# A change to a kernel

A Trainium2 kernel in raw Bass. Each change is traced through the code before it is run; then its result is given, and at the end why.

## The inputs

From the reference program:

~~~python
D_MODEL = 1024
BATCH = 1
SEQ = 512
DEPTH = 2
N_MIXERS = 3
ROPE_THETA = 500000.0
NORM_EPS = 1e-6
BLOCK = 128
NEG_INF = -1e30
SWA_HEADS = 16
SWA_KV_HEADS = 4
SWA_HEAD_DIM = D_MODEL // SWA_HEADS
SWA_GROUP = SWA_HEADS // SWA_KV_HEADS
SWA_WINDOW = 128
SWA_ROT = SWA_HEAD_DIM // 4
RWKV_HEAD_DIM = 64
RWKV_HEADS = D_MODEL // RWKV_HEAD_DIM
RWKV_DECAY_LORA = 64
RWKV_A_LORA = 64
RWKV_GATE_LORA = 160
RWKV_GN_EPS = 64e-5
MLA_HEADS = 16
MLA_NOPE = 64
MLA_ROPE = 32
MLA_V = 64
MLA_Q_LORA = 384
MLA_KV_LORA = 256
FFN_DIM = 2816
CONV_WIDTH = 3
F32 = jnp.float32
DEPTH_2 = 1
N_MEM = 256
A_HEADS = 4
A_HEAD_DIM = 64
A_V_DIM = 2 * A_HEAD_DIM
B_GROUPS = ((128, 1), (512, 4), (2048, 16))
B_HEADS_PER_GROUP = 4
B_HEAD_DIM = 128
C_HEADS = 4
C_HEAD_DIM = 128
N_BRANCHES = 3
BRANCH_WIDTH = 512
D_FF = -(-8 * D_MODEL // (3 * 256)) * 256
Q_BLOCK = 128
EPS = 1e-6
ALIBI_MAX_BIAS = 8.0
A_QK_COLS = A_HEADS * 2 * A_HEAD_DIM
A_V_COLS = A_HEADS * A_V_DIM
D_IN = sum(IN_SIZES)
def setup_inputs(seed=0):
    out = dict(first_inputs(seed))
    for name, value in second_inputs(seed + 1).items():
        if name != "x":
            out[name + "_2"] = value
    return out
def setup_inputs(seed=0):
    import zlib
    import numpy as np
    out = dict(_drawn_inputs(seed))
    spreads = {}
    factors = {'swa_q_gain': 6.419,
     'swa_k_gain': 5.587,
     'swa_sinks': 8.0,
     'rwkv_w1': 4.434,
     'rwkv_w2': 4.402,
     'rwkv_lnx_b': 7.229,
     'norm_mix_2': 4.928,
     'b_gate_2': 8.0,
     'a_q_norm_2': 8.0,
     'a_k_norm_2': 8.0,
     'a_lambda_q2_2': 44.368,
     'a_lambda_k2_2': 200.0,
     'a_subln_2': 29.43,
     'b_q_norm_2': 8.0,
     'b_k_norm_2': 8.0,
     'mem_norm_2': 8.0,
     'c_q_norm_2': 8.0,
     'c_k_norm_2': 8.0,
     'norm_ffn_2': 5.373}
    for name, (base, spread) in spreads.items():
        noise = np.random.default_rng([zlib.crc32(name.encode()), seed]).standard_normal(out[name].shape)
        drawn = base * np.exp(spread * noise) if base else spread * noise
        out[name] = __import__('jax').numpy.asarray(drawn.astype(out[name].dtype))
    for name, factor in factors.items():
        out[name] = (out[name] * factor).astype(out[name].dtype)
    return out
~~~

## The kernel

This version passes the check below. Parts that the changes do not touch are left out, as marked.

~~~python
import math
from contextlib import ExitStack
import numpy as np
import concourse.bass as bass
from concourse import mybir
F32 = mybir.dt.float32
F32R = mybir.dt.float32r
ALU = mybir.AluOpType
ACT = mybir.ActivationFunctionType
AX = mybir.AxisListType
P = 128
T = 512
D = 1024
KT = D // P
TT = T // P
FFN = 2816
FT = FFN // P
N_MEM = 256
# ... lines 19 to 23 left out
C = 64
NC = T // C
# ... lines 26 to 76 left out
    before, upto = [], []
# ... lines 78 to 81 left out
    after = [np.where(half_ == q, i > t, i < t) for q in range(2)]
# ... lines 83 to 93 left out
    col = np.arange(896)[None, :]
# ... lines 95 to 105 left out
CONST_SIZE = [sum(CONST_W[n] for n in s) for s in CONST_SETS]
# ... lines 107 to 112 left out
    def inc(self, ins, name):
        assert self.names[self.n % len(self.names)] == name, (name, self.names[self.n % len(self.names)])
        ins.then_inc(self.sem, 1)
        self.n += 1
    def wait(self, eng, j, name):
        eng.wait_ge(self.sem, j * len(self.names) + self.index[name] + 1)
# ... lines 119 to 121 left out
def build(nc, ctx, x_in, mem_in, w_in, vec_in, row_in, const_in, small_in, x_spill, out):
# ... lines 123 to 127 left out
    TOTAL = 53168
    start = -(-nc.sbuf_base // 64) * 64
    arena = nc.alloc_sbuf_tensor_at("arena", [P, TOTAL], F32, offset=start)
# ... lines 131 to 136 left out
    def at(off, *dims):
        n = int(np.prod(dims))
        assert off + n <= TOTAL, off + n
        v = arena[:, off:off + n]
        if len(dims) == 1:
            return v
        if len(dims) == 2:
            return v.rearrange("p (a b) -> p a b", a=dims[0])
        return v.rearrange("p (a b c) -> p a b c", a=dims[0], b=dims[1])
# ... lines 146 to 169 left out
        off = 0
# ... lines 171 to 175 left out
    def kview(buf, which, name):
        o, w = const(which, name)
        return buf[:, o:o + w]
    ident, ones, blk = (kview(kc, 0, n) for n in ("ident", "ones", "blk"))
    half = kview(kc, 0, "half")
    def vcol(name, i=0):
        return vec[:, VEC[name] + i:VEC[name] + i + 1]
    banks = ctx.enter_context(nc.psum_tensor("banks", [P, 8 * 512], F32))
# ... lines 184 to 199 left out
    off = 0
# ... lines 201 to 205 left out
    for name, kts in [("swa_k", KT)] * 2 + [("swa_q", KT)] * 8 + [(swapped.get(n, n), k) for n, k in tile_table()[12:]]:
        off = stored[name].pop(0)
# ... lines 208 to 212 left out
        for _, n in cut(kts):
# ... lines 214 to 235 left out
        before = [u for u in range(max(0, t - 2 * LIN_BANKS), t) if bank_index(u) == bank_index(t)]
# ... lines 237 to 261 left out
    def unit_list():
        out_ = []
        def add(ph, **k):
# ... lines 265 to 279 left out
    NBUF = 8
# ... lines 281 to 283 left out
    M = Mem()
    M.nsq = at(NORM, 2, 512)
    M.nacc, M.nrs = at(NORM + 1024, 512), at(NORM + 1536, 512)
    o = BASE + 2 * KT * T
    M.score = at(o, NBUF, 512); o += NBUF * 512
    M.q = at(o, KT, T); o += KT * T
    M.k = at(o, 4, T); o += 4 * T
    M.v = at(o, TT, 256); o += TT * 256
    M.turned = at(o, 4, 512); o += 4 * 512
    kp_swa = at(o, CONST_SIZE[1]); o += CONST_SIZE[1]
    M.o = pair(o, KT, T)
    M.pts = at(o, 2, 512); o += 1024
    SWA_SQ_AT = o
    M.sq = at(o, 2, 512); o += 1024
    M.rs = at(o, 2, 512); o += 1024
    M.u = at(o, 2, 512); o += 1024
    M.qn = at(o, 2, 512); o += 1024
    M.t1 = at(o, 2, 512); o += 1024
    M.pm = at(o, 2, 512); o += 1024
    M.sq_high, M.sq_low = ([nc.alloc_sbuf_tensor_at(f"swa_squares_{part}{i}", [P, T], F32R, offset=start + 4 * (a + T * i))[:, :]
                            for i in range(2)] for part, a in (("high", o), ("low", SWA_SQ_AT)))
    o += 1024
    M.blk_r = nc.alloc_sbuf_tensor_at("swa_blk_rounded", [P, P], F32R, offset=start + 4 * o)[:, :]
# ... lines 307 to 443 left out
    SG = {}
# ... lines 445 to 474 left out
    R = Mem()
    R.k = at(XAT, KT, T)
    PADDED = at(o, KT, T + 2)
    R.h = PADDED[:, :, 1:T + 1]; R.xx = at(o + KT * (T + 2), KT, T)
    o += 2 * KT * T + 2 * KT
    RAT = o
    R.r = at(o, KT, T); o += KT * T
    R.v = at(o, TT, D); o += TT * D
    W1H = o
    R.w1h = at(o, T); o += T
    R.a1h = at(o, T); o += T
    R.g1h = at(o, 2, T); o += 2 * T
# ... lines 487 to 492 stand in the diff
    R.w2 = [at(o + 2 * P * i, 2, P) for i in range(2)]
    o += 4 * P
    kp_rw = at(o, CONST_SIZE[2]); o += CONST_SIZE[2]
# ... lines 496 to 500 left out
    R.AR, R.BK = [], []
    for i in range(2):
# ... lines 503 to 509 stand in the diff
    R.NM = at(o, 2, 3, P); o += 768
    R.P2 = at(o, 2, 2, P); o += 512
    R.P4 = at(o, 2, 2, P); o += 512
    R.X = at(o, 2, C); o += P
# ... lines 514 to 520 stand in the diff
    R.m8, R.v8 = at(o, 8), at(o + 8, 8); o += 16
# ... lines 522 to 525 left out
    R.g2 = [g2_slot] * (KT - 1) + [at(TMP + 512 * 11, 2, P)]
    R.z = [[nc.alloc_sbuf_tensor_at(f"z_{part}{j}", [P, T], F32R, offset=start + 4 * (a + j * T))[:, :]
            for part, a in (("high", CORE), ("low", RAT))] for j in range(KT)]
# ... lines 529 to 540 left out
    BON_PE, BON_DVE, BON_ACT = ["sum"], ["rkk"], ["bon"]
    GATE_PE, GATE_DVE = ["gate"], ["z"]
# ... lines 543 to 553 stand in the diff
                (("pre_pe", PRE_PE), ("pre_act", PRE_ACT), ("pre_dve", PRE_DVE), ("pre_pool", PRE_POOL),
                 ("bonus_pe", BON_PE), ("bonus_dve", BON_DVE), ("gate_pe", GATE_PE), ("gate_dve", GATE_DVE),
# ... lines 556 to 562 stand in the diff
    R.h_low = [nc.alloc_sbuf_tensor_at(f"lora_low{i}", [P, T], F32R, offset=start + 4 * (W1H + i * T))[:, :] for i in range(2)]
    R.w2_high = [slot_low[:, 2 * P * i:2 * P * i + 2 * P].rearrange("p (a b) -> p a b", a=2) for i in range(2)]
    R.w2_low = [nc.alloc_sbuf_tensor_at(f"w2_low{i}", [P, 2 * P], F32R, offset=start + 4 * (BASE + 2 * P * i))[:, :]
                .rearrange("p (a b) -> p a b", a=2) for i in range(2)]
# ... lines 567 to 570 left out
    R.ga_high, R.ga_low = rounded("gate_hidden_high", GATE_AT, T), rounded("gate_hidden_low", W1H + 2 * T, T)
    R.gb = rounded("gate_hidden_rest", W1H + 3 * T, T)
    R.g2_high = [rounded(f"g2_high{i}", GATE_AT + T + 2 * P * i, 2 * P).rearrange("p (a b) -> p a b", a=2) for i in range(2)]
    g2_lows = [rounded("g2_low", G2_AT, P), rounded("g2_low_last", TMP + 512 * 11, P)]
    R.g2_low = [g2_lows[0]] * (KT - 1) + [g2_lows[1]]
# ... lines 576 to 578 left out
    w2_high, w2_low = sem("w2_high"), sem("w2_low")
# ... lines 580 to 587 stand in the diff
        return d, ch, 2 * ch + p
    w2_full = [sem(f"w2_full{i}") for i in range(2)]
# ... lines 590 to 596 stand in the diff
        def lora(j, n, bank, part=None):
            d = int(n[2])
            src, i = (R.w1h, 0) if n[:2] == "sw" else (R.a1h, 1)
# ... lines 600 to 616 left out
        def gate(j, bank, part=None):
# ... lines 618 to 628 left out
        def turn_y(j, n, bank):
            od.wait(pe, j, "bp" if n == "bt" else "yn")
            for t in range(TT):
                src = R.bp[:, t * P:(t + 1) * P] if n == "bt" else R.Y[j % 2][0][:, t, :, :].rearrange("p a b -> p (a b)")
                mm = pe.transpose(bank[:, t * P:(t + 1) * P], src, ident)
            op.inc(mm, n)
        def side(i, place):
# ... lines 636 to 658 left out
            elif at_ == (2, "masks") and j >= 2:
                if more:
                    ra.wait(pe, j + 1, "sa1")
                else:
                    od.wait(pe, j - 2, "y")
# ... lines 664 to 666 left out
            elif at_ == (2, "merge 2"):
                if j >= 2:
                    td.wait(pe, j - 2, "z")
                else:
                    ra.wait(pe, j + 1, "sa1")
                bonus(j, bank)
            elif at_ == (3, "masks") and j:
                ba.wait(pe, j, "bon")
                turn_y(j - 1, "bt", bank)
# ... lines 676 to 770 stand in the diff
                dc.wait(pe, st - 1, "S")
                ac.wait(pe, st - 1, "Y")
            for k in range(2):
                for p in range(2):
                    d, ch, n = lane(c, q, p)
# ... lines 776 to 778 left out
            pc.inc(mm, "R")
        def values(it, c, q, p, h):
# ... lines 781 to 787 stand in the diff
                    mm = pe.matmul(PP[0][hf(p), C * h:C * h + C], R.U[it % 2][hf(p), h, q, :], R.X[hf(p), h, :],
                                   start=True, stop=True)
# ... lines 790 to 796 stand in the diff
            ac.wait(pe, st, "SA")
            if c < TT - 1 or q == 0:
# ... lines 799 to 805 stand in the diff
            pc.inc(mm, "Y")
        def state_sum(it, q, d):
            c, g = it % TT, d ^ q
# ... lines 809 to 813 left out
        def second_state(it, q):
            if it % TT < TT - 1 or q == 0:
                ps.wait(pe, 2 * it + q, "S0")
                ps.inc(state_sum(it, q, 1), "S")
        eye = kview(kp_rw, 2, "eye64")
# ... lines 819 to 832 left out
        for i, (name, _) in enumerate(VARIANTS):
# ... lines 834 to 844 left out
        for t in tiles_of["rw_g1"]:
# ... lines 846 to 880 stand in the diff
                gate(KT - 1, psum[3])
# ... lines 882 to 900 stand in the diff
# ... lines 901 to 907 left out
    def act_rwkv(act, link, copy_tiles):
# ... lines 909 to 916 left out
        def kept(kt):
# ... lines 918 to 920 left out
            act.activation(R.stmp[:, (SG["xv"][0] + kt) % 2, :], R.h[:, kt, :], ACT.Identity, bias=ZB, scale=omv[:, kt:kt + 1]) \
               .then_inc(kept_ready, 1)
# ... lines 923 to 929 stand in the diff
# ... lines 930 to 933 left out
        def norm_k(j):
            rd.wait(act, j, "mx")
            link(act.activation(rn, rn, ACT.Ln, bias=ZB, scale=2.0 ** 40))
            ra.inc(act.activation(rn, rn, ACT.Exp, bias=LNB, scale=-0.5), "rn")
        def sigmoid(j, n, bank):
            d = int(n[2])
            dst, bias = (sw, "w0") if n[:2] == "sw" else (sa, "a0")
            rp.wait(act, j, n)
# ... lines 942 to 966 left out
        def factor(j, n):
            if n == "F":
                ra.inc(act.activation(R.F[j % 2], R.E.rearrange("p d n -> p (d n)"), ACT.Exp, bias=ZB, scale=-KAPPA), n)
                return
            d = int(n[2])
            inc, exc = G[d], sw[d]
            s = -KAPPA if d == 0 else KAPPA
            rd.wait(act, j, f"G{d}")
            if n[:2] == "er":
                i = act.activation(er[d], inc if d == 0 else exc, ACT.Exp, bias=ZB, scale=s)
            elif n[:2] == "ea":
                i = act.activation(ea[d], exc if d == 0 else inc, ACT.Exp, bias=ZB, scale=s)
            else:
                i = act.activation(ei[d], inc if d == 0 else exc, ACT.Exp, bias=ZB, scale=-s)
            ra.inc(i, n)
        def rstd(j):
            od.wait(act, j, "var")
            link(act.activation(R.v8, R.v8, ACT.Ln, bias=GNEPS, scale=1.0 / 64))
            oa.inc(act.activation(R.v8, R.v8, ACT.Exp, bias=ZB, scale=-0.5), "rstd")
        def shifted_bonus(j, bank):
# ... lines 987 to 993 stand in the diff
                od.wait(act, j - 2, "bp")
            ba.inc(act.activation(R.bon[j % 2], PP[1][:, 0:8], ACT.Copy), "bon")
# ... lines 996 to 1000 left out
        for i, (name, _) in enumerate(VARIANTS):
# ... lines 1002 to 1040 left out
        for i in range(ITERS + 1):
# ... lines 1042 to 1050 stand in the diff
            def outputs(q):
                it = i - 1
                pc.wait(act, 2 * it + q, "Y")
                for p in range(2):
# ... lines 1055 to 1089 stand in the diff
                    if c == 1:
                        rd.wait(act, j, "AR1")
                        rg.wait(act, j, "BK1")
# ... lines 1093 to 1099 left out
                if c == 3 and j:
# ... lines 1101 to 1108 stand in the diff
                    sigmoid(j + 1, "sw1", PP[1])
                if c == 2 and more:
                    factor(j + 1, "er0")
                if c == 3 and more:
                    factor(j + 1, "F")
# ... lines 1114 to 1121 stand in the diff
                    keep_bonus(j)
# ... lines 1123 to 1138 left out
            if off and c == 0 and j == KT - 1:
                rp.wait(act, KT - 1, "sa1")
                split_high(act, late_piece)
        rstd(KT - 1)
        shifted_bonus(KT - 1, psum[7])
# ... lines 1144 to 1150 stand in the diff
        def load_g2(j):
            pool.dma_start(R.g2[j][:, 0, :], small_in[:, 2 * D + j * P:2 * D + (j + 1) * P]).then_inc(g2_full, 16)
# ... lines 1153 to 1155 left out
        eye = kview(kp_rw, 2, "eye64")
        pl = linker(pool, sem("pool_core"))
        def k_a(j, d):
            ra.wait(pool, j, f"sa{d}")
            rd.wait(pool, j, "kkn")
            if j:
                bd.wait(pool, j - 1, "rkk")
# ... lines 1163 to 1173 left out
        for name, _ in VARIANTS[:4]:
# ... lines 1175 to 1194 left out
        def second_low(j):
            flat = lambda v: v.rearrange("p a b -> p (a b)")
            pool.wait_ge(w2_high, j)
            pool.tensor_tensor(flat(R.w2_low[j % 2]), flat(R.w2[j % 2]), flat(R.w2_high[j % 2]).bitcast(F32), ALU.subtract) \
                .then_inc(w2_low, 1)
# ... lines 1200 to 1206 stand in the diff
                pool.wait_ge(gate_high, 4)
                pool.tensor_tensor(R.ga_low, R.g1h[:, 0, :], R.ga_high.bitcast(F32), ALU.subtract).then_inc(gate_low, 1)
        def gate_weights_low(j):
# ... lines 1210 to 1212 left out
            pool.tensor_tensor(rest, R.g2[j][64:96, 1, :], rest.bitcast(F32), ALU.subtract).then_inc(g2_low, 1)
            pool.wait_ge(g2_low, j + 1)
        for i in range(ITERS):
            j, c = i // TT, i % TT
            more = j + 1 < KT
# ... lines 1218 to 1227 stand in the diff
                hidden_low(0)
# ... lines 1229 to 1232 left out
            if c == 0 and j == KT - 1:
                rd.wait(pool, j, "AR1")
                load_back()
            if c == 0 and j >= 3:
                tp.wait(pool, j - 3, "gate")
                load_g2(j - 2)
            if c == 3 and j == KT - 1:
                tp.wait(pool, j - 2, "gate")
# ... lines 1241 to 1264 left out
    def dve_rwkv(dve, link, move_values):
# ... lines 1266 to 1278 left out
        for i, (name, mu) in enumerate(VARIANTS):
            for kt in range(KT):
                n_ = KT * i + kt
                to = R.stmp[:, (SG["xv"][0] + n_) % 2, :]
# ... lines 1283 to 1291 left out
                else:
# ... lines 1293 to 1295 left out
                    dve.scalar_tensor_tensor(to, s[:, kt, :], vcol("mu", 8 * mu + kt), h[:, kt, :],
                                             ALU.mult, ALU.add).then_inc(xv_ready, 1)
# ... lines 1298 to 1300 left out
                moved.update({(2, 4): KT - 2, (3, 1): KT - 1})
# ... lines 1302 to 1315 stand in the diff
        def kk(j):
            ra.wait(dve, j, "rn")
            if j:
                rg.wait(dve, j - 1, "kd1")
            rd.inc(dve.scalar_tensor_tensor(kkn, R.k[:, j, :], vcol("k_k", j), rn, ALU.mult, ALU.mult), "kkn")
        def decay_sums(j, d, part=slice(0, T)):
            ra.wait(dve, j, f"sw{d}")
            rd.wait(dve, j, "kkn")
            if j:
                rg.wait(dve, j - 1, "BK1")
                ra.wait(dve, j - 1, "F")
            link(dve.tensor_tensor_scan(G[d][:, part], reset[:, part], sw[d][:, part], 0.0, ALU.mult, ALU.add))
        def chunk_sums(j, d):
# ... lines 1329 to 1331 left out
            to = slice(0, NC - 1) if d == 0 else slice(1, NC)
# ... lines 1333 to 1359 left out
            od.inc(dve.tensor_tensor(R.bp.rearrange("p (t h d) -> p t h d", t=TT, h=2), v4, b4, ALU.mult), "bp")
# ... lines 1361 to 1373 left out
        def y_normed(j):
            oa.wait(dve, j, "rstd")
            od.inc(dve.tensor_tensor(y8(j, 0), y8(j, 0), bc(R.v8), ALU.mult), "yn")
# ... lines 1377 to 1383 stand in the diff
        dve.wait_ge(kp_full, 16 * N_KP)
# ... lines 1385 to 1397 left out
        def spread(i, slot):
# ... lines 1399 to 1451 left out
            if j == KT - 1 and c and slot in ("U2", "U5"):
                z_low(2 * c - 2 if slot == "U5" else 2 * c - 3) if slot == "U5" or c > 1 else None
        for i in range(ITERS + 1):
            off, seq = i < ITERS, i > 0
# ... lines 1456 to 1465 stand in the diff
                dc.inc(dve.tensor_tensor(R.X, both_x[:, :, 0:C], R.TK[it % 2][:, :, 2 * P + C * q:2 * P + C * q + C], ALU.add), "X")
            def new_state(q):
                it = i - 1
# ... lines 1469 to 1472 left out
                ps.wait(dve, st, "S")
                link(dve.tensor_tensor(R.sum, state_sums, R.S, ALU.add))
# ... lines 1475 to 1512 stand in the diff
        y_centre(KT - 1)
# ... lines 1514 to 1524 left out
    def _(sp):
# ... lines 1526 to 1575 left out
    def _(pe):
        def tile(t, rhs, gate=None, mid=None, at_=None, part=None):
# ... lines 1578 to 1581 left out
            for p, (b0, n) in zip(pieces_of[t], cut(kts_of[t])):
# ... lines 1583 to 1585 left out
                for b in range(n):
# ... lines 1587 to 1592 left out
                    dst = bank_of(t)[:, 0:x[0].shape[-1]]
# ... lines 1594 to 1663 left out
        def project(names, rhs, gate=None, first=None):
            seq = [(name, f, t, N_MEM if name in ("c_k", "c_v") else T) for name in names
                   for f, t in enumerate(tiles_of[name])]
            def small(i):
                if i == 0 and first:
                    first()
                if 1 <= i <= len(seq):
                    name, f, _, width = seq[i - 1]
# ... lines 1672 to 1705 left out
        def attend(ph):
            us = units[ph]
            L = LAG[ph]
            A = att(ph)
            def scores(U):
                u, q, h, c, g = U["u"], U["qb"], U["h"], U["c"], U["g"]
                if u >= 3:
                    pe.wait_ge(AT_P if ph == "c" else AT_M, u - 2)
                ks = slice(U["lo"] * P, (U["lo"] + U["n"]) * P)
                qs = slice(q * P, (q + 1) * P)
                if ph == "c":
                    lhs, rhs = B.cq[:, h, qs], B.ck[:, h, ks]
                elif g == 0:
                    lhs, rhs = B.bq[:, 0, qs], B.bk[:, 0, ks]
                else:
                    pe.matmul(psum[2 + u % 3][:, 0:P], B.bq[:, 1, qs], B.bk[:, 1, qs], start=True, stop=True)
                    pe.matmul(psum[2 + u % 3][:, P:2 * P], B.bq[:, 2, qs], B.bk[:, 2, qs], start=True, stop=True).then_inc(AT_S, 1)
                    return
                pe.matmul(psum[2 + u % 3][:, 0:U["n"] * P], lhs, rhs, start=True, stop=True).then_inc(AT_S, 1)
# ... lines 1725 to 1748 left out
            last = {"c": "c_q"}.get(ph, f"b_k{ph[-1]}")
# ... lines 1750 to 1917 left out
    def _(act):
# ... lines 1919 to 1950 left out
        def copy_tiles(name, dst, func=ACT.Copy, only=None, buffers=2, ahead=True, split_first=(), split_alone=False):
# ... lines 1952 to 1970 left out
        def square(name, j, src, width=T):
            n = NORMS.index(name)
            if name != "mem":
                act.wait_ge(x_ready, NXB[name] + j + 1)
            if j >= 2:
                act.wait_ge(N_ACC, (KT - 1) * n + j - 1)
            elif j == 0:
                act.wait_ge(N_ACC, (KT - 1) * n)
            else:
                act.wait_ge(N_ST, n)
            act.activation(M.nsq[:, j % 2, 0:width], src[:, j, :], ACT.Square).then_inc(N_SQ, 1)
# ... lines 1982 to 2005 left out
        def attend(ph):
            us = units[ph]
            L = LAG[ph]
# ... lines 2009 to 2149 left out
        def values(name, width=T):
            h = {"b_v1": "b0", "b_v2": "b1", "b_v3": "b2", "c_v": "b3"}.get(name)
            if h:
                act.wait_ge(AT_V, units[h][-1]["u"] + 1)
            copy_tiles(name, lambda k: (B.pts[:, (VT[name][0] + k) % 2, 0:width], P))
# ... lines 2155 to 2312 left out
    def _(dve):
        link = linker(dve, dve_chain)
        def norm(name, src=xT, dst=None, tmp=None, width=T):
# ... lines 2316 to 2391 left out
        def hn_tiles(name, n, gain, dst, width=T, src=None, after=None):
# ... lines 2393 to 2412 left out
        def move_values(name, dst, only=None):
# ... lines 2414 to 2440 left out
        def attend(ph):
            us = units[ph]
            L = LAG[ph]
# ... lines 2444 to 2563 left out
            def product(i):
                dve_free(dve, f"hid{L}", i)
                if L < 2:
                    dve.wait_ge(conv_done, 44 * L + 2 * i + 2)
                    dve.wait_ge(sem("silu"), FT * L + i + 1)
                    a, b = F.sg[:, (FT * L + i) % 2, :], F.acc[:, (44 * L + 2 * i + 1) % 4, :]
                else:
                    dve.wait_ge(glu_gate, i + 1)
                    dve.wait_ge(up_scaled, 44 * L + 2 * i + 2)
                    a, b = F.sg[:, i % 2, :], F.up[:, 1, :]
                dve.tensor_tensor(F.stmp[:, (SG[f"hid{L}"][0] + i) % 2, :], a, b, ALU.mult).then_inc(hid_ready, 1)
                if i:
                    low(i - 1)
# ... lines 2577 to 2700 left out
    both = lambda n: np.concatenate([a[n][0][0], a[n][0][1]], axis=1)
# ... lines 2702 to 2731 left out
    col = lambda v: np.asarray(v).reshape(-1, P).T
    two = lambda v: np.concatenate([v, v])[:, None]
# ... lines 2734 to 2768 left out
~~~

## The check

Each version is built for the chip and then run in the instruction-level simulator with its race detector on. The run must end, and the outputs must be finite and agree with the reference within bounds. A version can fail by a data race, a semaphore race, a deadlock, NaN or inf, wrong values, a read of memory that it has not written, or a refusal by the build. The simulator fills memory that was never written with NaN and refuses most reads of bytes that still belong to an earlier tile. The race detector takes semaphore waits and drains, with what follows from them, as order. Queue order serves between TensorE's matmuls and transposes, except in the row-tile case below; on another engine it does not order a compute instruction's write after an earlier compute instruction's read, whatever the distance. It also counts as data races, when nothing orders them, two engines on one PSUM bank and 32-partition quadrant, reads included; two matmuls from different row tiles of one tiling mode into one bank and quadrant; and two Pool instructions in which different Q7 cores both read or both write the same 16 partitions, the cores being counted from each operand's start partition. A wait on an engine's compute instruction covers its earlier compute instructions. Most reads of SBUF or PSUM bytes last written under another tensor's name are refused, padding included.

## Change 1, to the kernel above

~~~diff
--- before.py
+++ after.py
@@ -487,6 +487,7 @@
     R.xv = [pair(o, KT, T), pair(o + 2 * KT * T, KT, T)]
     o += 4 * KT * T
     R.stmp = at(o, 2, T); o += 2 * T
+    VT_AT = o
     R.vt = at(o, T); o += T
     assert o <= TOTAL, o
     o = BASE
@@ -503,7 +504,10 @@
         R.AR.append([at(o + 1024 * d, NC, 2, C) for d in range(2)]); o += 2048
         R.BK.append([[at(o + 1024 * d + 512 * i_, T) for i_ in range(2)] for d in range(2)]); o += 2048
     R.Y = [[at(o + 1024 * i + 512 * d, TT, 2, C) for d in range(2)] for i in range(2)]; o += 2048
-    R.AM = [at(o + 768 * i, 2, 2, 3 * C) for i in range(2)]; o += 2 * 768
+    lane_at = lambda i, q: o + 384 * (i % 3 + 2 if q else i % 2)
+    R.AM = [arena[:, lane_at(i, 0):2 * lane_at(i, 1) - lane_at(i, 0)].rearrange("p (q b) -> p q b", q=2)[:, :, 0:384]
+            .rearrange("p q (h b) -> p h q b", h=2) for i in range(6)]
+    o += 5 * 384
     R.TK = [at(o + 768 * i, 2, 384) for i in range(2)]; o += 2 * 768
     R.U = [at(o + 256 * i, 2, 2, C) for i in range(2)]; o += 512
     R.D = at(o, 2, 2, C); o += 256
@@ -514,7 +518,7 @@
     R.SA = at(o, 2, C); o += P
     R.S = at(o, 2, C); o += P
     R.sum = at(o, 2, C); o += P
-    R.bp, R.zt = at(o, T), at(o + T, T); o += 2 * T
+    R.bp = at(o, T); o = max(o + T, VT_AT)
     R.F = [at(o + 16 * i, 2 * NC) for i in range(2)]; o += 32
     R.E, R.cc, R.dd = at(o, 2, NC), at(o + 16, 2, NC), at(o + 32, 2, NC); o += 48
     R.bon = [at(o + 8 * i, 8) for i in range(2)]; o += 16
@@ -543,11 +547,11 @@
     POST_PE, POST_ACT, POST_DVE = ["bt", "yt"], ["rstd", "zt"], ["bp", "ysum", "var", "yn", "y"]
     two = lambda *s: [f"{n}_{h}" for n in s for h in range(2)]
     STATE_PE = ["S0", "S"]
-    INV_PE = ["NT", "A"] + two("S1") + ["S2_0", "U2_0", "S2_1", "U2_1", "S3_0", "U3_0", "S3_1", "U3_1"] + \
-        two("T", "U4", "Q1", "U5", "Q2", "U6")
-    INV_ACT = two("S1", "S2", "S3", "T", "Q1", "Q2")
-    INV_DVE = two("DT", "D", "M", "U2", "U3", "U4", "U5", "U6")
-    INV_POOL = two("U1")
+    SCORE_PE, MASK_DVE = ["NT", "A"], ["DT", "N", "D", "M"]
+    INV_PE = ["S1", "ID", "S2", "U2", "S3", "U3", "U4", "T", "Q1", "U5", "Q2", "U6"]
+    INV_ACT = ["S1", "S2", "U2", "U3", "U4", "T", "Q1", "Q2"]
+    INV_DVE = ["U1", "W4", "W8", "U5", "U6"]
+    INV_POOL = ["W2"]
     SEQ_PE, SEQ_ACT, SEQ_DVE = ["R", "SA", "Y"], ["SA", "Y"], ["X", "S"]
     def steps():
         return [Steps(sem("core_" + n), l) for n, l in
@@ -556,7 +560,7 @@
                  ("post_pe", POST_PE), ("post_act", POST_ACT), ("post_dve", POST_DVE),
                  ("inv_pe", INV_PE), ("inv_act", INV_ACT), ("inv_dve", INV_DVE), ("inv_pool", INV_POOL),
                  ("seq_pe", SEQ_PE), ("state_pe", STATE_PE), ("seq_act", SEQ_ACT), ("seq_dve", SEQ_DVE),
-                 ("bonus_act", BON_ACT))]
+                 ("bonus_act", BON_ACT), ("score_pe", SCORE_PE), ("mask_dve", MASK_DVE))]
     late_piece = pieces_of[tiles_of["rw_o"][0]][0] + SPLITS - 1
     slot_high, slot_low = wsplit[late_piece % SPLITS]
     R.h_high = [slot_high[:, 0:T], slot_high[:, T:2 * T]]
@@ -580,8 +584,15 @@
     ITERS = KT * TT
     PI, PJ, PX, PP = psum[0:2], psum[2:4], psum[4:6], psum[6:8]
     both_x = banks[:, 2048:3072].rearrange("p (h b) -> p h b", h=2)
+    both_i = banks[:, 0:1024].rearrange("p (h b) -> p h b", h=2)
+    both_j = banks[:, 1024:2048].rearrange("p (h b) -> p h b", h=2)
+    by_lane = lambda v: v.rearrange("p h (q c) -> p h q c", q=2)
+    turned_masks = lambda: R.P4[:, :, 1, :]
+    merge_masks = lambda i: R.NM[:, :, 0:2 + i % 2:1 + i % 2, :]
+    early = lambda i: i < ITERS and i % TT != 0
     state_sums = PP[0][:, P:2 * P].rearrange("p (d b) -> p d b", d=2)
     hf = lambda i: slice(64 * i, 64 * i + 64)
+    shifted = lambda j: R.Y[j % 2][1].rearrange("p t h c -> p (t h c)")
     def lane(c, q, p):
         d = p ^ q
         ch = c if d == 0 else TT - 1 - c
@@ -590,7 +601,7 @@
     g2_full = sem("g2_full")
     kept_ready = sem("kept_ready")
     def pe_rwkv(pe, tile, two_tiles, three_tiles, turn_values, wait_split):
-        rp, ra, rd, rg, bp, bd, tp, td, op, oa, od, p2, a2, d2, g2, pc, ps, ac, dc, ba = steps()
+        rp, ra, rd, rg, bp, bd, tp, td, op, oa, od, p2, a2, d2, g2, pc, ps, ac, dc, ba, sp, md = steps()
         def ss(j, bank):
             ra.wait(pe, j, "ksq")
             rp.inc(pe.matmul(bank, blk, rn, start=True, stop=True), "ss")
@@ -676,95 +687,107 @@
             elif at_ == (3, "merge 1") and j:
                 oa.wait(pe, j - 1, "zt")
                 turn_y(j - 1, "yt", bank)
-        def scores(i):
+        def turned_scores(i):
             j, c = i // TT, i % TT
             AR, BK = R.AR[j % 2], R.BK[j % 2]
             if c == 0:
                 rd.wait(pe, j, "AR1")
                 rg.wait(pe, j, "BK1")
             if i:
-                a2.wait(pe, i - 1, "Q2_1")
+                a2.wait(pe, i - 1, "T")
             for q in range(2):
                 for p in range(2):
                     d, ch, n = lane(c, q, p)
                     for h in range(2):
                         mm = pe.matmul(PJ[h][hf(p), C * q:C * q + C], AR[d][hf(h), n, 0, :], BK[d][0][hf(h), C * n:C * n + C],
                                        start=True, stop=True)
-            p2.inc(mm, "NT")
-            if i:
-                d2.wait(pe, i - 1, "U6_1")
+            sp.inc(mm, "NT")
+        def scores(i):
+            j, c = i // TT, i % TT
+            AR, BK = R.AR[j % 2], R.BK[j % 2]
+            if early(i):
+                md.wait(pe, i, "N")
+            elif i:
+                d2.wait(pe, i - 1, "U6")
+            into = PJ if early(i) else PI
             for k in range(2):
                 for q in range(2):
                     for p in range(2):
                         d, ch, n = lane(c, q, p)
                         for h in range(2):
-                            mm = pe.matmul(PI[h][hf(p), 256 * q + P * k:256 * q + P * k + P], BK[d][k][hf(h), C * n:C * n + C],
+                            mm = pe.matmul(into[h][hf(p), 256 * q + P * k:256 * q + P * k + P], BK[d][k][hf(h), C * n:C * n + C],
                                            AR[d][hf(h), n, :, :].rearrange("p a b -> p (a b)"), start=True, stop=True)
-            p2.inc(mm, "A")
-        def product(bank, col, lhs, rhs, flip=0):
-            for q in range(2):
-                for p in range(2):
-                    mm = pe.matmul(bank[hf(p ^ flip), col + C * q:col + C * q + C], lhs(hf(p), q), rhs(hf(p), q), start=True, stop=True)
-            return mm
-        def both_heads(into, col, lhs, rhs):
-            last = [None, None]
+            sp.inc(mm, "A")
+        def both(into, col, lhs, rhs, turned_in):
             for q in range(2):
                 for p in range(2):
                     for h in range(2):
-                        last[h] = pe.matmul(into[h][hf(p ^ h), col + C * q:col + C * q + C], lhs(hf(p), h, q), rhs(hf(p), h, q),
-                                            start=True, stop=True)
-            return last
-        def half_of(buf, h, k):
-            return lambda r, q: buf[r, h, k, C * q:C * q + C]
-        def halves_of(buf, k):
+                        r, to = (hf(p ^ h), hf(p)) if turned_in else (hf(p), hf(p ^ h))
+                        mm = pe.matmul(into[h][to, col + C * q:col + C * q + C], lhs(r, h, q), rhs(r, h, q), start=True, stop=True)
+            return mm
+        def half_of(buf, k):
             return lambda r, h, q: buf[r, h, k, C * q:C * q + C]
-        def square(i, h, s):
+        def lanes_of(buf):
+            return lambda r, h, q: buf[r, h, q, :]
+        unit = lambda r, h, q: eye[r, :]
+        def square(i, s):
             if s == 1:
-                d2.wait(pe, i, f"D_{h}")
-                m, mt = (lambda r, q: R.D[r, h, q, :]), half_of(R.NM, h, 0)
+                md.wait(pe, i, "M" if early(i) else "D")
+                m, mt = lanes_of(R.D), half_of(R.P4, 1)
             else:
-                a2.wait(pe, i, f"S{s - 1}_{h}")
+                a2.wait(pe, i, f"S{s - 1}")
                 src = R.P2 if s == 2 else R.P4
-                m, mt = half_of(src, h, 0), half_of(src, h, 1)
+                m, mt = half_of(src, 0), half_of(src, 1)
             if s < 3:
-                product(PJ[h], 0, mt, m)
-                mm = product(PJ[h], P, m, mt)
+                both(PJ, 0, mt, m, s == 2)
+                mm = both(PJ, P, m, mt, s == 2)
             else:
-                mm = product(PJ[h], 0, m, mt)
-            p2.inc(mm, f"S{s}_{h}")
-        def grow(i, h, s):
-            u = lambda r, q: R.U[i % 2][r, h, q, :]
+                mm = both(PJ, 0, m, mt, False)
+            p2.inc(mm, f"S{s}")
+        def turn_heads(i):
+            md.wait(pe, i, "M")
+            p2.inc(both(PI, P, unit, lanes_of(R.D), False), "ID")
+        def grow(i, s):
+            u = lanes_of(R.U[i % 2])
             if s == 2:
-                d2.wait(pe, i, f"M_{h}")
-                g2.wait(pe, i, f"U1_{h}")
-                lhs = half_of(R.P2, h, 1)
+                d2.wait(pe, i, "U1")
+                g2.wait(pe, i, "W2")
+                mm = both(PI, 0, lanes_of(R.D), u, True)
             elif s == 3:
-                d2.wait(pe, i, f"U2_{h}")
-                lhs = half_of(R.P4, h, 1)
+                d2.wait(pe, i, "W4")
+                a2.wait(pe, i, "U2")
+                mm = both(PI, 0, half_of(R.P2, 0), u, False)
             elif s == 4:
-                d2.wait(pe, i, f"U3_{h}")
-                lhs = lambda r, q: R.D[r, h, q, :]
+                d2.wait(pe, i, "W8")
+                a2.wait(pe, i, "U3")
+                mm = both(PI, 0, half_of(R.P4, 0), u, True)
             else:
-                a2.wait(pe, i, f"Q{s - 4}_{h}")
-                lhs, u = half_of(R.P2, h, 1), half_of(R.P2, h, 0)
-            p2.inc(product(PI[h], 0, lhs, u, flip=h if s > 4 else 0), f"U{s}_{h}")
+                a2.wait(pe, i, f"Q{s - 4}")
+                mm = both(PI, 2 * P, half_of(R.P2, 1), half_of(R.P2, 0), True)
+            p2.inc(mm, f"U{s}")
         def merge(i, m):
-            u = lambda r, h, q: R.U[i % 2][r, h, q, :]
+            u = lanes_of(R.U[i % 2])
             if m == 1:
-                a2.wait(pe, i, "T_1")
-            d2.wait(pe, i, f"U{m + 3}_1")
-            both_heads(PJ, 0, halves_of(R.NM, m), u)
-            mm = both_heads(PJ, P, u, lambda r, h, q: eye[r, :])
+                a2.wait(pe, i, "U4")
+            else:
+                d2.wait(pe, i, "U5")
+            both(PI, 0, lambda r, h, q: merge_masks(i)[r, h, m - 1, C * q:C * q + C], u, False)
+            p2.inc(both(PI, P, u, unit, False), f"Q{m}")
+        def turn_tokens(i):
+            j, c = i // TT, i % TT
+            d2.wait(pe, i, "W8")
+            for d in range(2):
+                ch = lane(c, 0, d)[1]
+                for k in range(2):
+                    pe.transpose(PJ[d][:, P * k:P * k + P], R.BK[j % 2][d][k][:, ch * P:(ch + 1) * P], ident)
+        def tokens(i):
+            j, c = i // TT, i % TT
             for h in range(2):
-                p2.inc(mm[h], f"Q{m}_{h}")
-        def tokens(i, h):
-            j, c = i // TT, i % TT
-            a2.wait(pe, i, f"S3_{h}")
-            ch = lane(c, 0, h)[1]
-            for k in range(2):
-                pe.transpose(PJ[h][:, P * k:P * k + P], R.BK[j % 2][h][k][:, ch * P:(ch + 1) * P], ident)
-            v = lambda r, q: R.v[r, lane(c, q, r.start // 64)[1], j * P + C * h:j * P + C * h + C]
-            p2.inc(product(PJ[h], 2 * P, lambda r, q: R.AM[i % 2][r, h, q, C:2 * C], v), f"T_{h}")
+                for q in range(2):
+                    for p in range(2):
+                        mm = pe.matmul(PJ[h][hf(p), 2 * P + C * q:2 * P + C * q + C], R.AM[i % 6][hf(p), h, q, C:2 * C],
+                                       values(i, c, q, p, h), start=True, stop=True)
+            p2.inc(mm, "T")
         def read_state(it, q):
             j, c, st = it // TT, it % TT, 2 * it + q
             if st:
@@ -781,7 +804,7 @@
             return R.v[hf(p), lane(c, q, p)[1], it // TT * P + C * h:it // TT * P + C * h + C]
         def solve(it, q):
             c, st = it % TT, 2 * it + q
-            d2.wait(pe, it, "U6_1")
+            d2.wait(pe, it, "U6")
             dc.wait(pe, st, "X")
             for h in range(2):
                 for p in range(2):
@@ -790,7 +813,7 @@
             pc.inc(mm, "SA")
             for h in range(2):
                 for p in range(2):
-                    pe.matmul(PX[h][hf(p), C:2 * C], R.AM[it % 2][hf(p), h, q, 2 * C:3 * C], values(it, c, q, p, h),
+                    pe.matmul(PX[h][hf(p), C:2 * C], R.AM[it % 6][hf(p), h, q, 2 * C:3 * C], values(it, c, q, p, h),
                               start=False, stop=False)
         def advance_state(it, q):
             c, st = it % TT, 2 * it + q
@@ -799,7 +822,7 @@
                 ps.inc(state_sum(it, q, 0), "S0")
             for h in range(2):
                 for p in range(2):
-                    mm = pe.matmul(PX[h][hf(p), C:2 * C], R.AM[it % 2][hf(p), h, q, 0:C], R.SA[hf(p), h, :],
+                    mm = pe.matmul(PX[h][hf(p), C:2 * C], R.AM[it % 6][hf(p), h, q, 0:C], R.SA[hf(p), h, :],
                                    start=False, stop=True)
                     if c == TT - 1 and q == 1 and h == 0:
                         ps.inc(mm, ("S0", "S")[p])
@@ -846,35 +869,33 @@
             pe.wait_ge(*release[t])
         ra.wait(pe, 0, "sa1")
         pe.wait_ge(kp_full, 16 * N_KP)
+        turned_scores(0)
+        scores(0)
         for i in range(ITERS + 1):
             off, seq = i < ITERS, i > 0
             if off:
-                scores(i)
+                square(i, 1)
             if seq:
                 read_state(i - 1, 0)
             if i == ITERS:
                 gate(KT - 2, psum[2])
             if off:
+                turn_heads(i)
                 side(i, "masks")
-                square(i, 0, 1)
-                square(i, 1, 1)
+                square(i, 2)
             if seq:
                 solve(i - 1, 0)
             if off:
-                for s in (2, 3):
-                    for h in range(2):
-                        square(i, h, s)
-                        grow(i, h, s)
+                grow(i, 2)
+                square(i, 3)
             if seq:
                 advance_state(i - 1, 0)
-            if off:
-                tokens(i, 0)
-            if seq:
                 second_state(i - 1, 0)
             if off:
-                tokens(i, 1)
-                grow(i, 0, 4)
-                grow(i, 1, 4)
+                grow(i, 3)
+                turn_tokens(i)
+                grow(i, 4)
+                tokens(i)
             if seq:
                 read_state(i - 1, 1)
             if i == ITERS:
@@ -882,19 +903,25 @@
             if off:
                 side(i, "last sum")
                 merge(i, 1)
+                if early(i + 1):
+                    turned_scores(i + 1)
                 side(i, "merge 1")
-                for h in range(2):
-                    grow(i, h, 5)
+                grow(i, 5)
+                if early(i + 1):
+                    scores(i + 1)
             if seq:
                 solve(i - 1, 1)
             if off:
                 merge(i, 2)
                 side(i, "merge 2")
-                for h in range(2):
-                    grow(i, h, 6)
             if seq:
                 advance_state(i - 1, 1)
                 second_state(i - 1, 1)
+            if off:
+                grow(i, 6)
+                if i + 1 < ITERS and not early(i + 1):
+                    turned_scores(i + 1)
+                    scores(i + 1)
         od.wait(pe, KT - 2, "y")
         turn_y(KT - 1, "bt", psum[7])
         z_split = lambda kt: R.z[kt]
@@ -923,7 +950,7 @@
         for kt in range(KT):
             kept(kt)
             high(0, kt)
-        rp, ra, rd, rg, bp, bd, tp, td, op, oa, od, p2, a2, d2, g2, pc, ps, ac, dc, ba = steps()
+        rp, ra, rd, rg, bp, bd, tp, td, op, oa, od, p2, a2, d2, g2, pc, ps, ac, dc, ba, sp, md = steps()
         def ksq(j):
             if j:
                 rd.wait(act, j - 1, "AR1")
@@ -987,7 +1014,7 @@
             op.wait(act, j, "bt")
             if j:
                 od.wait(act, j - 1, "y")
-            oa.inc(act.activation(R.zt, bank, ACT.Identity, bias=vcol("lnx_b", j)), "zt")
+            oa.inc(act.activation(shifted(j), bank, ACT.Identity, bias=vcol("lnx_b", j)), "zt")
         def keep_bonus(j):
             bp.wait(act, j, "sum")
             if j >= 2:
@@ -1042,9 +1069,11 @@
             off, seq = i < ITERS, i > 0
             j, c = i // TT, i % TT
             more = j + 1 < KT
-            def ev(name, h, dst, n):
-                p2.wait(act, i, f"{name}_{h}")
-                a2.inc(act.activation(dst, PJ[h][:, 0:n], ACT.Copy), f"{name}_{h}")
+            def ev(name, dst, src):
+                p2.wait(act, i, name)
+                a2.inc(act.activation(dst, src, ACT.Copy), name)
+            def grown(s):
+                ev(f"U{s}", R.U[i % 2].rearrange("p h q c -> p h (q c)"), both_i[:, :, 0:P])
             def solved(q):
                 pc.wait(act, 2 * (i - 1) + q, "SA")
                 ac.inc(act.activation(R.SA.rearrange("p a b -> p (a b)"), PP[0][:, 0:P], ACT.Copy), "SA")
@@ -1055,35 +1084,33 @@
                     d, ch, n = lane(it % TT, q, p)
                     o_ = act.activation(R.Y[it // TT % 2][d][hf(p), ch, :, :], both_x[hf(p), :, C:2 * C], ACT.Copy)
                 ac.inc(o_, "Y")
-            flat = lambda v: v.rearrange("p a b -> p (a b)")
+            pairs = lambda v: v.rearrange("p h k b -> p h (k b)")
             if off:
                 if c == 0 and more:
                     ksq(j + 1)
                 if i == 0:
                     act.preload_act_table_set("natural_log_exp_and_others")
-                for h in range(2):
-                    ev("S1", h, flat(R.P2[:, h, :, :]), 256)
+                ev("S1", pairs(R.P2), both_j[:, :, 0:2 * P])
                 if i == 0:
                     act.activation(R.h_high[0], R.w1h, ACT.Copy).then_inc(h_high, 1)
                     w2_split(1)
+                ev("S2", pairs(R.P4), both_j[:, :, 0:2 * P])
             if seq:
                 solved(0)
             if off:
-                for h in range(2):
-                    ev("S2", h, flat(R.P4[:, h, :, :]), 256)
+                grown(2)
                 if c == 3 and j:
                     rstd(j - 1)
-                for h in range(2):
-                    ev("S3", h, flat(R.D[:, h, :, :]), P)
                 if c == 0 and more:
                     norm_k(j + 1)
-                if c == 3 and more:
-                    factor(j + 1, "ei1")
             if seq:
                 outputs(0)
             if off:
-                for h in range(2):
-                    ev("T", h, R.TK[i % 2][:, h, :], 384)
+                grown(3)
+                if c == 3 and more:
+                    factor(j + 1, "ei1")
+                grown(4)
+                ev("T", R.TK[i % 2], both_j[:, :, 0:3 * P])
                 if i == 0:
                     act.activation(R.h_high[1], R.a1h, ACT.Copy).then_inc(h_high, 1)
                 if j == KT - 1 and c:
@@ -1101,8 +1128,7 @@
                     shifted_bonus(j - 1, PP[1])
                 if c == 3 and more:
                     factor(j + 1, "ea1")
-                for h in range(2):
-                    ev("Q1", h, flat(R.P2[:, h, :, :]), 256)
+                ev("Q1", pairs(R.P2), both_i[:, :, 0:2 * P])
                 if c == 0 and more:
                     sigmoid(j + 1, "sw0", PP[1])
                 if c == 1 and more:
@@ -1114,8 +1140,7 @@
             if seq:
                 solved(1)
             if off:
-                for h in range(2):
-                    ev("Q2", h, flat(R.P2[:, h, :, :]), 256)
+                ev("Q2", pairs(R.P2), both_i[:, :, 0:2 * P])
                 if c == 2 and more:
                     factor(j + 1, "ea0")
                 if c == 2:
@@ -1144,7 +1169,7 @@
         z_high(KT - 2)
         z_high(KT - 1)
     def pool_rwkv(pool, advance, advance_tiles, load_back):
-        rp, ra, rd, rg, bp, bd, tp, td, op, oa, od, p2, a2, d2, g2, pc, ps, ac, dc, ba = steps()
+        rp, ra, rd, rg, bp, bd, tp, td, op, oa, od, p2, a2, d2, g2, pc, ps, ac, dc, ba, sp, md = steps()
         def load_w2(j):
             pool.dma_start(R.w2[j % 2], small_in[:, 0:2 * D].rearrange("p (a b) -> p a b", a=2)[:, :, j * P:(j + 1) * P]) \
                 .then_inc(w2_full[j % 2], 16)
@@ -1200,7 +1225,7 @@
         def hidden_rest(k):
             if k == 0:
                 pool.wait_ge(gate_high, 1)
-                g2.wait(pool, TT + 1, "U1_1")
+                g2.wait(pool, TT + 1, "W2")
                 pool.tensor_tensor(R.gb[32:64, :], R.g1h[32:64, 1, :], R.ga_high[32:64, :].bitcast(F32), ALU.subtract)                     .then_inc(gate_low, 1)
                 pool.wait_ge(gate_low, 1)
             else:
@@ -1218,10 +1243,12 @@
             if c == 0 and j + 2 < KT:
                 rp.wait(pool, j, "sa1")
                 load_w2(j + 2)
+            p2.wait(pool, i, "ID")
+            a2.wait(pool, i, "S1")
             for h in range(2):
-                d2.wait(pool, i, f"D_{h}")
-                g2.inc(pool.tensor_tensor(R.U[i % 2][:, h, :, :], R.D[:, h, :, :],
-                                          eye.unsqueeze(1).to_broadcast([P, 2, C]), ALU.add), f"U1_{h}")
+                w_ = pool.tensor_tensor(R.D[:, h, :, :], R.P2[:, h, 1, :].rearrange("p (q c) -> p q c", q=2),
+                                        eye.unsqueeze(1).to_broadcast([P, 2, C]), ALU.add)
+            g2.inc(w_, "W2")
             if c == 0:
                 k_sum(j)
             if i == 0:
@@ -1302,14 +1329,14 @@
                 if (i, kt) in moved:
                     move_values("rw_v", lambda f: R.v[:, :, f * P:(f + 1) * P], only=moved[i, kt])
         low(XV - 1)
-        rp, ra, rd, rg, bp, bd, tp, td, op, oa, od, p2, a2, d2, g2, pc, ps, ac, dc, ba = steps()
+        rp, ra, rd, rg, bp, bd, tp, td, op, oa, od, p2, a2, d2, g2, pc, ps, ac, dc, ba, sp, md = steps()
         lanes = kview(kp_rw, 2, "lane_mask").rearrange("p (q b) -> p q b", q=2)
         diag = kview(kp_rw, 2, "diag").rearrange("p (q b) -> p q b", q=2)
         below = const(2, "diag_t")[0]
         below = kp_rw[:, below:below + 3 * P].rearrange("p (m b) -> p m b", m=3)
         reset = kview(kp_rw, 2, "reset")
         c8 = lambda v: v.rearrange("p (c t) -> p c t", c=NC)
-        flat = lambda v: v.rearrange("p a b -> p (a b)")
+        eyes = kview(kp_rw, 2, "eye64").unsqueeze(1).unsqueeze(1).to_broadcast([P, 2, 2, C])
         def floor_k(j, bank):
             rp.wait(dve, j, "ss")
             rd.inc(dve.tensor_scalar(rn, bank, 1e-24, None, ALU.max), "mx")
@@ -1377,7 +1404,7 @@
         def y_out(j, bank):
             op.wait(dve, j, "yt")
             oa.wait(dve, j, "zt")
-            od.inc(dve.scalar_tensor_tensor(R.r[:, j, :], bank, vcol("lnx_w", j), R.zt, ALU.mult, ALU.add), "y")
+            od.inc(dve.scalar_tensor_tensor(R.r[:, j, :], bank, vcol("lnx_w", j), shifted(j), ALU.mult, ALU.add), "y")
         link(dve.memset(R.E, 0.0))
         floor_k(0, psum[2])
         kk(0)
@@ -1456,10 +1483,23 @@
             j, c = i // TT, i % TT
             more = j + 1 < KT
             def add_u(s):
-                for h in range(2):
-                    p2.wait(dve, i, f"U{s}_{h}")
-                    u = flat(R.U[i % 2][:, h, :, :])
-                    d2.inc(dve.tensor_tensor(u, PI[h][:, 0:P], u, ALU.add), f"U{s}_{h}")
+                p2.wait(dve, i, f"U{s}")
+                u = R.U[i % 2].rearrange("p h q c -> p h (q c)")
+                d2.inc(dve.tensor_tensor(u, both_i[:, :, 2 * P:3 * P], u, ALU.add), f"U{s}")
+            def with_unit(dst, src, name):
+                d2.inc(dve.tensor_tensor(by_lane(dst), by_lane(src), eyes, ALU.add), name)
+            def mask_turned(n):
+                sp.wait(dve, n, "NT")
+                md.inc(dve.tensor_tensor(turned_masks(), both_j[:, :, 0:P], below[:, 0, :].unsqueeze(1).to_broadcast([P, 2, P]),
+                                         ALU.mult), "DT")
+                md.inc(dve.tensor_tensor(merge_masks(n), both_j[:, :, 0:P].unsqueeze(2).to_broadcast([P, 2, 2, P]),
+                                         below[:, 1:3, :].unsqueeze(1).to_broadcast([P, 2, 2, P]), ALU.mult), "N")
+            def mask_scores(n):
+                four = (both_j if early(n) else both_i).rearrange("p h (q b) -> p h q b", q=2)
+                sp.wait(dve, n, "A")
+                md.inc(dve.tensor_tensor(R.D, four[:, :, :, 0:C], diag.unsqueeze(1).to_broadcast([P, 2, 2, C]), ALU.mult), "D")
+                md.inc(dve.tensor_tensor(R.AM[n % 6], four[:, :, :, C:4 * C], lanes.unsqueeze(1).to_broadcast([P, 2, 2, 3 * C]),
+                                         ALU.mult), "M")
             def add_values(q):
                 it = i - 1
                 pc.wait(dve, 2 * it + q, "R")
@@ -1475,38 +1515,39 @@
                 n = 2 * c_ + q
                 f = R.F[it // TT % 2][:, n:16 - n:15 - 2 * n].unsqueeze(2).to_broadcast([P, 2, C])
                 dc.inc(dve.tensor_tensor(R.S, R.sum, f, ALU.mult), "S")
+            if off and not early(i):
+                mask_turned(i)
+                mask_scores(i)
             if off:
-                p2.wait(dve, i, "NT")
-                for h in range(2):
-                    d2.inc(dve.tensor_tensor(R.NM[:, h, :, :], PJ[h][:, 0:P].unsqueeze(1).to_broadcast([P, 3, P]), below, ALU.mult),
-                           f"DT_{h}")
-                p2.wait(dve, i, "A")
-                four = [PI[h].rearrange("p (q b) -> p q b", q=2) for h in range(2)]
-                for h in range(2):
-                    d2.inc(dve.tensor_tensor(R.D[:, h, :, :], four[h][:, :, 0:C], diag, ALU.mult), f"D_{h}")
+                p2.wait(dve, i, "ID")
+                with_unit(R.U[i % 2].rearrange("p h q c -> p h (q c)"), both_i[:, :, P:2 * P], "U1")
             if seq:
                 add_values(0)
             if off:
-                for h in range(2):
-                    d2.inc(dve.tensor_tensor(R.AM[i % 2][:, h, :, :], four[h][:, :, C:4 * C], lanes, ALU.mult), f"M_{h}")
                 spread(i, "M")
-                add_u(2)
+                a2.wait(dve, i, "S2")
+                with_unit(R.P2[:, :, 0, :], R.P4[:, :, 1, :], "W4")
                 spread(i, "U2")
-                add_u(3)
+                p2.wait(dve, i, "S3")
+                with_unit(R.P4[:, :, 0, :], both_j[:, :, 0:P], "W8")
             if seq:
                 new_state(0)
             if off:
                 spread(i, "U3")
-                add_u(4)
                 spread(i, "U4")
             if seq:
                 add_values(1)
             if off:
+                if early(i + 1):
+                    mask_turned(i + 1)
+                spread(i, "U5")
                 add_u(5)
-                spread(i, "U5")
-                add_u(6)
+                if early(i + 1):
+                    mask_scores(i + 1)
             if seq:
                 new_state(1)
+            if off:
+                add_u(6)
         y_bonus(KT - 1)
         y_mean(KT - 1)
         y_average(KT - 1)
~~~

### Trace

1. The diff, hunk by hunk.
 - `VT_AT` names R.vt's offset.
 - `R.AM` becomes six views over five 384-word slots.
 - `R.zt` goes, and `o = max(o + T, VT_AT)`.
 - Step lists: the inverse steps lose their per-head split; `SCORE_PE` and `MASK_DVE` are new, giving `sp` and `md`.
 - New views: `both_i` (banks 0-1), `both_j` (banks 2-3), `turned_masks` in P4, `merge_masks` in NM, `early`, and `shifted` in R.Y.
 - PE: `turned_scores`, `scores`, `both`, `square`, `turn_heads`, `grow`, `merge`, `turn_tokens` and `tokens` are rewritten; the loop is reordered so the next trip's scores come early.
 - ACT: both heads per evacuation; U2, U3 and U4 are copied by ACT; zt goes to `shifted(j)`.
 - Pool: `W2` is written to R.D; `hidden_rest` waits on W2.
 - DVE: `U1`, `W4`, `W8`, `add_u(5)`, `add_u(6)`, and masks for i+1.

2. Space. From the start of xv (W1H + 2048) to `VT_AT` is 16384 + 1024 = 17408 words. If the core starts there (that line is left out), the old sum is AR/BK 8192, Y 2048, AM 1536, TK 1536, U 512, D 256, NM 768, P2 512, P4 512, X 128, SA/S/sum 384, bp/zt 1024 = 17408, exactly `VT_AT`. The new sum adds 384 and drops 512, giving 17280, and `max` lifts it back to 17408. The exact match supports the assumed start, and R.F onward keep their places.

3. AM slots. Lane 0 uses slot i%2, lane 1 uses slot i%3+2. i=0: slots 0,2; i=1: 1,3; i=2: 0,4; i=3: 1,2; i=5: 1,4. For i=3 the stride is 384, so the slice `0:384` is whole. The unused tail of the view for i=2 runs past the five slots, but nothing indexes it. Does `mask_scores(i+1)` overwrite a slot still in use? Lane 0 of i+1 shares with i-1, last read by `advance_state(i-1, 0)`; `new_state(0)` waits on the later `S` before that mask is issued on DVE. Lane 1 of i+1 shares with i-2, used in trip i-1. No overlap remains.

4. `shifted(j)` is R.Y[j%2][1], 4·2·64 = 512 columns. ACT writes it after `rstd(j)`, which waits `var`, a step after `ysum` in POST_DVE. The next overwrite is `outputs` of pair j+2, reached through PE's `Y`, and `solve` before it waits `X` from DVE. The `y_out` call sites are left out; `turn_y(j-1, "yt")` is in c = 3 of the next pair, so a DVE place at or soon after it comes before that `X`. Nothing printed breaks this reuse.

5. Row tiles. In `both`, bank h and output half t always take rows t^h, whichever `turned_in`. ID, U2, U3, U4, Q1, U5 and U6 in PI therefore keep one row tile per bank and half. Scores take rows `hf(h)`; the next writer of that bank waits on `md`, so those matmuls are finished. In PJ, S3 is read by W8, and `turn_tokens` has `d2.wait(pe, i, "W8")`. The following token matmuls run in a different tiling mode from the full transposes. `turned_scores(i+1)` waits `T`. PJ closes.

6. SBUF order within a trip. W2 overwrites R.D after `p2.wait(pool, i, "ID")` and `a2.wait(pool, i, "S1")`; S1 and ID are the readers of the old D. W4 overwrites P2's first half after `a2` S2, which follows PE's S2. W8 overwrites P4's first half after PE's S3. U4 reads that after waiting W8. `mask_turned(i+1)` writes P4's second half after sp `NT` of i+1, issued behind U4 on PE. All of these have a line.

7. PI inside one trip. ID (columns P:2P) is read by DVE `U1`; `grow(i, 2)` waits `U1` before writing the same banks. U2 is copied by ACT and `grow(i, 3)` waits `a2` U2; U3 likewise before U4; `merge(i, 1)` waits `a2` U4. Q1 is copied by ACT and U5 waits `Q1`; `merge(i, 2)` waits `d2` U5; `grow(i, 6)` waits `Q2`. Each PE write is behind the previous reader.

8. PI across trips. U6 of trip i-1 is written to PI columns 2P:3P at the end of PE's trip, and DVE reads it in `add_u(6)`: `both_i[:, :, 2 * P:3 * P]`. What holds PE's next write of banks 0-1? For a trip that is not early (i = 4, 8, ...), `scores(i)` has `elif i: d2.wait(pe, i - 1, "U6")`, so it is held. For an early trip, `scores(i)` goes into PJ and takes the other branch, `md.wait(pe, i, "N")`.

9. By hand, i = 0 to 1. DVE in trip 0 issues `mask_turned(1)`, `add_u(5)`, `mask_scores(1)` (md `M` of 1), then `add_u(6)` last. PE in trip 0 ends with `grow(0, 6)`; `early(1)` is true, so no scores follow. PE in trip 1: `square(1, 1)` waits md `M` of 1 and writes PJ; `read_state(0, 0)` has st = 0 and skips its waits; `turn_heads(1)` waits `md.wait(pe, i, "M")`, already met, and writes PI columns P:2P, banks 0 and 1, all four quadrants.
 Does md `M` of 1 cover `add_u(6)` of trip 0? No: the mask comes earlier on DVE, and a wait covers only earlier instructions.

10. Can another PE wait before `turn_heads` cover it in a middle trip? At i = 6, `read_state(5, 0)` has st = 10 and waits dc `S` of 9, produced by `new_state(1)` in DVE's trip 5, which stands just before `add_u(6)` of trip 5. The `ac` wait on `Y` of 9 is met by ACT, whose Y follows PE's own Y, also before it. `d2.wait(pe, it, "U6")` is in `solve(i - 1, 0)`, after `turn_heads`, `side` and `square(i, 2)`. Lines 776 to 778 lie inside the lane loop of `read_state`; no wait is printed there. The last trip with `turn_heads`, i = 31, is early and has the same order. So nothing orders DVE's read of U6 before PE's ID write.

11. The columns differ (2P:3P against P:2P), so the sums would survive. The Trainium skill's PSUM page says that a TensorE write and a VectorE read of one bank and quadrant collide even at disjoint columns, and must be guarded by bank and quadrant.

12. Weighing. Space, AM reuse, the zt move and the row tiles close. The missing order between `add_u(6)` of trip i-1 and `turn_heads(i)` is present on every early trip, first at i = 1, and depends on no timing for the detector. The forecast is a PSUM data race on banks 0 and 1; no earlier deadlock or build refusal appears in the printed lines.

Verdict before the run: it fails with a data race (chance of passing: 7 in 100).

### Result

The version failed with a data race.

~~~text
PsumBankConflict: PSUM bank conflict (core 0): PE WRITE(banks) and the earlier DVE READ(banks) both use PSUM bank 0, partitions 0-31, and nothing orders them: the earlier instruction is DVE instruction #721 and engine PE is only synchronized with DVE instructions through #720.
Prior Instruction I-28514 : DVE TensorTensor wait:S[core_inv_pe]>=12 out=[dt.float32@arena_49_set+48944:[[53168, 128], [1, 256]]] in=[dt.float32@banks_set+256:[[4096, 128], [512, 2], [1, 128]], dt.float32@arena_49_set+48944:[[53168, 128], [1, 256]]] op=AluOpType.add  update:S[core_inv_dve]++1
Current Instruction I-5058 :  PE Matmult wait:S[core_mask_dve]>=8 out=[dt.float32@banks_set+128:[[4096, 64], [1, 64]]] in=[dt.float32@arena_49_set+49456:[[53168, 64], [1, 64]], dt.float32@arena_49_set+18208:[[53168, 64], [1, 64]]] start_tensor_calc=True stop_tensor_calc=True tile_size=(64, 64) tile_position=(0, 0) 
~~~

## Trying a fix

Steps 8 to 10 found this fault. `core_inv_pe>=12` marks U6 of trip 0, read by `add_u(6)` as DVE #721; `core_mask_dve>=8` is `M` of trip 1, covering DVE only through #720. `turn_heads` must also wait for U6 of trip `i - 1`; its own start is the earliest conflicting write.

~~~diff
--- before.py
+++ after.py
@@ -747,4 +747,6 @@
         def turn_heads(i):
             md.wait(pe, i, "M")
+            if i:
+                d2.wait(pe, i - 1, "U6")
             p2.inc(both(PI, P, unit, lanes_of(R.D), False), "ID")
         def grow(i, s):
~~~

The wait places DVE's last read of banks 0-1 in trip `i - 1` before the ID write of trip `i`, and also precedes `side(i, "masks")`, as the old wait in `scores` did. U6's producers all stand before trip i on PE, so no cycle appears in the printed code. Counts and space stay the same. The printed reuse of P2, P4, NM, D, U and AM closes; the left-out parts of `side` and `spread`, whose neighbours moved, carry the remaining risk of a hidden second race. Chance of passing: 71 in 100.

The patched version passed the check.

The pass confirms that the race is gone and that it hid no fault the simulator reports; the patched version was not run on a chip. The patch cures the fault. On early trips it gives up the overlap of `add_u(6)` with ID and with what PE queues between ID and `solve(i - 1, 0)`, that is `side(i, "masks")` and `square(i, 2)`; on the others `scores` already waits. The same wait could stand in PE's loop, just before `turn_heads(i)`. The forecast leaves `side` and `spread` open, since parts of them are left out.

## Why change 1 failed

The old kernel was protected by `d2.wait(pe, i - 1, "U6_1")`, which `scores` made before writing PI in every trip after the first.

The deciding rule is the check's own, one bank and quadrant. The Trainium skill's PSUM page gives the chip the same one: a collision raises an error and spoils reads. A chip would be harmed whenever the two overlap (not run).

The trace in hindsight. The forecast before the change was right. Step 9 decided it, and the message confirms the order it found on DVE. The two column offsets in the message bear out that the columns in step 11 are disjoint. Its words "so the sums would survive" are false for a chip: the ID write leaves the bytes of U6 alone, but a read that collides with it can return wrong values, and `add_u(6)` would put them into `R.U`.

Step 2 assumed the core's start, step 4 lacked the `y_out` call sites, and step 10 depended on left-out lines in `read_state`. The message settles the doubt of step 10 for trip 1 only. The patched version's pass settles steps 2 and 4 as far as the simulator sees, since the patch leaves those lines alone. Step 6 did not examine `merge_masks`, whose slot 0 is shared by consecutive trips; NT of i+1 follows `merge(i, 1)` on PE.

To carry over. When a change moves a producer to other PSUM banks, list the waits it made for the old banks and check that the next writer of those banks is still ordered after their last reader on another engine, by bank and quadrant rather than by column.
